# A change to a kernel

A Trainium2 kernel in Tile. Each change is traced through the code before it is run; then its result is given, and at the end why.

## The inputs

From the reference program:

~~~python
D_MODEL = 1024
BATCH = 1
SEQ = 1024
DEPTH = 1
HEAD_DIM = 64
ATTN_HEADS = 8
RWKV_HEADS = 8
ATTN_WIDTH = ATTN_HEADS * HEAD_DIM
RWKV_WIDTH = RWKV_HEADS * HEAD_DIM
MIX_WIDTH = ATTN_WIDTH + RWKV_WIDTH
DECAY_LORA = 64
ICLR_LORA = 64
GATE_LORA = 128
RWKV_COLS = 3 * RWKV_WIDTH + DECAY_LORA + ICLR_LORA + GATE_LORA
IN_COLS = 3 * ATTN_WIDTH + RWKV_COLS
DILATED_PATTERNS = ((128, 1), (512, 4), (2048, 16))
ATTN_BLOCK = 128
D_FF = -(-8 * D_MODEL // (3 * 256)) * 256
NORM_EPS = 1e-6
LNX_EPS = 64e-5
kernel_name = 'hymba_dilated_attn_rwkv7_swiglu'
_first_inputs = setup_inputs
_narrow_inputs = setup_inputs
~~~

The reference program's inputs, by name, type and shape:

~~~text
x: float32 [1, 1024, 1024]
norm1_g: float32 [1, 1024]
w_in: float32 [1, 1024, 3328]
q_norm_g: float32 [1, 64]
k_norm_g: float32 [1, 64]
attn_out_g: float32 [1, 512]
rwkv_mu: float32 [1, 1792]
w0: float32 [1, 512]
w2: float32 [1, 64, 512]
a0: float32 [1, 512]
a2: float32 [1, 64, 512]
g2: float32 [1, 128, 512]
k_k: float32 [1, 512]
k_a: float32 [1, 512]
r_k: float32 [1, 8, 64]
lnx_g: float32 [1, 512]
lnx_b: float32 [1, 512]
w_out: float32 [1, 1024, 1024]
norm2_g: float32 [1, 1024]
w_gate: float32 [1, 1024, 2816]
w_up: float32 [1, 1024, 2816]
w_down: float32 [1, 2816, 1024]
~~~

## The kernel

This version passes the check below. Parts that the changes do not touch are left out, as marked.

~~~python
import math
from contextlib import ExitStack
import concourse.bass as bass
import concourse.tile as tile
from concourse import mybir
from concourse._compat import with_exitstack
F32 = mybir.dt.float32
F32R = mybir.dt.float32r
AF = mybir.ActivationFunctionType
ALU = mybir.AluOpType
AX = mybir.AxisListType
PSUM = bass.MemoryType.PSUM
DRAM = bass.MemoryType.DRAM
S = 1024
D = 1024
KT = 8
DFF = 2816
NFF = DFF // 128
# ... lines 19 to 25 stand in the diff
NVAL = 3
NPT = 4
GLAT = 5
HOLD = {"DVE": 200}
PASSES = 2
LATER = 1
GPOOL = 3
# ... lines 33 to 38 stand in the diff
NFIX = C_MASK
LAG = {"PE": 200, "ACT": 145, "DVE": 140, "POOL": 65, "SP": 900}
OWN = {"PE": 0, "ACT": 100, "DVE": 130, "POOL": 95, "SP": 900}
def bc(ap, shape):
    return ap.broadcast_to(shape)
class Op:
    def __init__(self, eng, name, fn, a, k):
        self.eng, self.name, self.fn, self.a, self.k = eng, name, fn, a, k
class Lane:
    def __init__(self, kind, eng):
        self.kind, self.eng = kind, eng
    def __getattr__(self, name):
        fn = getattr(self.eng, name)
        return lambda *a, **k: Op(self.kind, name, fn, a, k)
class Wait:
    def __init__(self, *marks):
        self.marks = marks
class Mark:
    def __init__(self, mark):
        self.mark = mark
class Get:
    def __init__(self, kind="bank", n=None):
        self.kind, self.n = kind, n
class Free:
    def __init__(self, tag, kind="bank"):
        self.tag, self.kind = tag, kind
# ... lines 65 to 67 left out
class Flow:
    def __init__(self):
        self.now, self.clk, self.marks, self.streams = 0.0, {}, {}, []
        self.slots, self.keys, self.count, self.shared = {}, {}, {}, set()
        self.free, self.weights = {}, 0.0
    def tile(self, pool, shape, dtype, name, tag=None, bufs=1):
        tag = tag or name
        t = pool.tile(shape, dtype, name=name, tag=tag, bufs=bufs)
        n = self.count.get((id(pool), tag), 0)
        self.count[id(pool), tag] = n + 1
        self.keys[t.tensor.name] = id(pool), tag, n % bufs
        return t
    def add(self, rank, gen):
        s = Stream(gen, rank)
        s.t = self.now
        self.streams.append(s)
        self.streams.sort(key=lambda s: s.rank)
        return s
    def scan(self, op):
# ... lines 87 to 91 left out
        args = [("out" if i == 0 else "in", v) for i, v in enumerate(op.a)] + list(op.k.items())
# ... lines 93 to 98 left out
        if op.eng == "PE":
            if op.name == "transpose":
                op.cost, op.m = 110, 128
            else:
                n, m, k = size(op.k["out"]), size(op.k["lhsT"]), op.k["lhsT"].shape[0]
                passes = 1 if op.k["lhsT"].dtype != F32 else PASSES if max(m, k) <= 64 else 4
                op.cost, op.m = 0.4167 * n * passes + 3, m
        elif op.eng == "SP":
            op.cost = 0
            op.bytes = 4 * max(size(v) * v.shape[0] for k, v in aps)
        elif op.eng == "POOL":
            op.cost = (280 if op.k.get("op") == ALU.pow else 100) + 93 * ptr + n * (168 if op.k.get("op") == ALU.pow else
                                            {"tensor_tensor": 2.15, "tensor_copy": 3.4}.get(op.name, 1.1))
        elif op.eng == "ACT":
# ... lines 113 to 115 left out
    def advance(self, s):
        while s.head is None and not s.done:
# ... lines 118 to 125 left out
            elif isinstance(s.head, Free):
# ... lines 127 to 130 left out
    def ready(self, s):
# ... lines 132 to 136 left out
        if isinstance(op, Get):
            t, n = sorted(self.free[op.kind].values()), op.n or 1
            return t[n - 1] if len(t) >= n else None
        r = self.clk.get(op.eng, 0.0)
        if op.eng == "SP":
            r = max(r, self.clk.get("queues", 0.0) - 3000)
        for keys, which in ((op.rd, 0), (op.wr, 0), (op.wr, 1)):
            for k in keys:
                if k in self.slots:
                    for e, t in self.slots[k][which].items():
                        if e != op.eng or (e == "SP" and (keys is op.rd or which)):
                            r = max(r, t + LAG[e] + (60 if op.eng == "PE" else 0))
# ... lines 149 to 151 left out
    def issue(self, s, r):
# ... lines 153 to 156 left out
        if isinstance(op, Get):
            free = self.free[op.kind]
            s.gift = sorted(free, key=free.get)[:op.n or 1]
# ... lines 160 to 165 left out
        if op.eng == "SP":
# ... lines 167 to 169 left out
        else:
            if op.eng == "PE":
                start = max(start, self.weights + 0.833 * op.m)
                self.weights = start
            self.clk[op.eng] = end = start + op.cost
        for keys, which in ((op.rd, 1), (op.wr, 0)):
            for k in keys:
                self.slots.setdefault(k, ({}, {}))[which][op.eng] = end
        s.t = end + (LAG["SP"] if op.eng == "SP" else 0)
# ... lines 179 to 181 left out
    def run(self, until):
        while True:
            best = None
            for s in self.streams:
                self.advance(s)
            held = {}
            for s in self.streams:
                if s.done:
                    continue
                r = self.ready(s)
                if r is None:
                    continue
                if isinstance(s.head, Op):
                    eng = s.head.eng
                    if eng in held and max(r, self.now) + s.head.cost > held[eng]:
                        continue
                    if eng in HOLD and s.rank == 3.1 and self.now < r <= self.now + HOLD[eng]:
                        held[eng] = min(r, held.get(eng, r))
                if best is None or r < best[0]:
                    best = r, s
                    if r <= self.now:
                        break
            self.streams = [s for s in self.streams if not s.done]
            if all(s.done for s in until):
                return
            assert best, [(s.gen.__name__, s.head.marks) for s in self.streams if isinstance(s.head, Wait)]
            self.now = max(self.now, best[0])
            self.issue(best[1], best[0])
@with_exitstack
def hymba_kernel(ctx: ExitStack, tc: tile.TileContext, x, w_in, w2a2, g2, w_out, w_gate, w_up,
                 w_down, vecs, norm1_g, norm2_g, attn_out_g, lnx_g, lnx_b, cst, tab, out):
    nc = tc.nc
    ctx.enter_context(tc.manual_schedule())
    flow = Flow()
    ACT, DVE, POOL = Lane("ACT", nc.scalar), Lane("DVE", nc.vector), Lane("POOL", nc.gpsimd)
    PE, SP = Lane("PE", nc.tensor), Lane("SP", nc.sync)
    T = flow.tile
    const = ctx.enter_context(tc.tile_pool(name="const", bufs=1))
    psum = ctx.enter_context(tc.tile_pool(name="psum", bufs=1, space=PSUM))
    dram = ctx.enter_context(tc.tile_pool(name="dram", bufs=1, space=DRAM))
    flow.shared.add(id(psum))
    flow.free["bank"] = {f"bank{i}": 0.0 for i in range(4)}
    def bank(tag):
        return T(psum, [128, 512], F32, tag)
    cs = const.tile([128, NFIX], F32, name="cs")
    vc = const.tile([128, NV], F32, name="vc")
    ident = cs[:, C_ID:C_ID + 128]
    nhalf = const.tile([128, 16], F32, name="nhalf")
    omm = const.tile([128, 14], F32, name="omm")
    w0h = const.tile([128, 8], F32, name="w0h")
    kah = const.tile([128, 8], F32, name="kah")
    def col(i):
        return vc[:, i:i + 1]
    q_d = [dram.tile([512, S], F32, name=f"q{p}_d") for p in "hl"]
    k_d = [dram.tile([512, S], F32, name=f"k{p}_d") for p in "hl"]
# ... lines 237 to 242 stand in the diff
        yield ACT.activation(hi, src, AF.Copy)
        yield eng.tensor_tensor(out=lo, in0=src, in1=hi.bitcast(F32), op=ALU.subtract)
    def passes(hi_a, lo_a, hi_b, lo_b):
        return ((hi_a, hi_b), (hi_a, lo_b), (lo_a, hi_b))
    def transposes(ps, src, n=4):
        for j in range(n):
            yield PE.transpose(out=ps[:, j * 128:(j + 1) * 128], in_=src[:, j * 128:(j + 1) * 128], identity=ident)
    def transpose_split(src, hi, lo, gain=None):
        for g in range(2):
            if gain:
                yield from gain(g)
            tag = yield Get()
            ps = bank(tag)
            yield from transposes(ps, src[:, 512 * g:512 * g + 512])
            n = 4 // len(hi[g])
            for j, (h, l) in enumerate(zip(hi[g], lo[g])):
                yield from split(ps[:, 128 * n * j:128 * n * j + 128 * n].rearrange("p (k t) -> p k t", k=n), h, l)
            yield Free(tag)
    def mm3(out, a, b, asl, bsl, ks=range(KT)):
        n, last = 0, 3 * len(ks) - 1
        for x_, y_ in passes(*a, *b):
            for k in ks:
                yield PE.matmul(out=out, lhsT=x_[:, k, asl], rhs=y_[:, k, bsl], start=(n == 0), stop=(n == last))
                n += 1
    def row_rsqrt(rs, ss, xt, sq):
        yield ACT.activation(sq, xt, AF.Square, accum_out=ss)
        yield POOL.tensor_scalar(out=ss, in0=ss, scalar1=1.0 / D, scalar2=1e-6, op0=ALU.mult, op1=ALU.add)
        yield pow_rsqrt(rs, ss)
    def norm_T(pool, xt, xn, gbc, hi, lo, e):
        rs = T(pool, [128, 1], F32, f"nrs{e}")
        yield from row_rsqrt(rs, T(pool, [128, 1], F32, f"nss{e}"), xt, xn)
        yield DVE.scalar_tensor_tensor(out=xn, in0=xt, scalar=rs[:, 0:1], in1=gbc, op0=ALU.mult, op1=ALU.mult)
        yield from transpose_split(xn, hi, lo)
    px = tc.tile_pool(name="px", bufs=1)
    PX = px.__enter__()
    p1 = tc.tile_pool(name="p1", bufs=1)
    P1 = p1.__enter__()
    def inputs(h, q, n):
        if h:
            return [T(P1, [128, 4, HB], F32R, f"xn1{q}{n}")]
# ... lines 283 to 285 left out
    xin = [[[inputs(h, q, n) for n in "hl"] for q in range(2)] for h in range(2)]
    tc.swap_default_side()
    pr = tc.tile_pool(name="pr", bufs=1)
    PR = pr.__enter__()
    tc.swap_default_side()
    pw = tc.tile_pool(name="pw", bufs=1)
    PW = pw.__enter__()
# ... lines 293 to 299 left out
    Ssets = [[T(PR, [128, 128], F32, f"S{i}{p}") for p in range(2)] for i in range(2)]
# ... lines 301 to 304 left out
    gains = [bank("chain0"), bank("chain1")]
    nrs = PR.tile([128, 8], F32, name="nrs")
    def intake():
        grow = T(PR, [1, D], F32, "grow", tag="kb")
        for i in range(8):
            tag, bufs = ([("M", 3)] * 3 + [("VS", 2)] * 2 + [("ra", 3)] * 3)[i]
            xts[i] = T(PR, [128, D], F32, "xt", tag=tag, bufs=bufs)
# ... lines 312 to 331 left out
    def warm():
        z = T(PR, [128, HB], mybir.dt.bfloat16, "z", tag="kbT", bufs=2)
        yield POOL.memset(z, 0.0)
        ps = bank("mm1")
        for i in range(NWARM):
            yield PE.matmul(out=ps, lhsT=z[:, 0:128], rhs=z, start=(i == 0), stop=(i == NWARM - 1))
    def spread():
        ones = T(PR, [1, 128], F32, "ones", tag="Sp", bufs=2)
        yield POOL.memset(ones, 1.0)
        yield Wait("grow")
        for g in range(2):
            yield PE.matmul(out=gains[g], lhsT=ones, rhs=xts["grow"][:, 512 * g:512 * g + 512], start=True, stop=True)
        yield Mark("gains")
    def prepare():
        yield POOL.memset(nhalf, -0.5)
        yield Wait("vecs")
        yield DVE.tensor_scalar(out=omm, in0=vc[:, V_MU:V_MU + 14], scalar1=-1.0, scalar2=1.0, op0=ALU.mult, op1=ALU.add)
        yield DVE.tensor_scalar(out=w0h, in0=vc[:, V_W0:V_W0 + 8], scalar1=0.5, scalar2=None, op0=ALU.mult)
        yield DVE.tensor_scalar(out=kah[:, 0:4], in0=vc[:, V_KA:V_KA + 4], scalar1=0.5, scalar2=None, op0=ALU.mult)
        yield DVE.tensor_scalar(out=kah[:, 4:8], in0=vc[:, V_KA:V_KA + 4], scalar1=-0.5, scalar2=1.0, op0=ALU.mult, op1=ALU.add)
        for p in Ssets:
            for s in p:
                yield POOL.memset(s, 0.0)
        for t in Rb + Ub:
            yield POOL.memset(t, 0.0)
        for t in Vb:
            yield POOL.memset(t.rearrange("p c t -> p (c t)"), 0.0)
        yield Wait("constants")
        yield Mark("prepared")
    def squares():
        sq = T(PR, [128, D], mybir.dt.bfloat16, "xsq", tag="rx")
        for i in range(8):
            yield Wait(("xin", i), *([("x", 3)] if i >= 4 else []))
            yield from row_rsqrt(nrs[:, i:i + 1], T(PR, [128, 1], F32, "nss", bufs=2), xts[i], sq)
            yield Mark(("rs", i))
    def norms(e):
        for i in range(e, 8, 4):
            h, o = i // 4, 128 * (i % 4)
            xn = xts[i]
            yield Wait(("rs", i), "gains")
            def gain(g):
                xg = xn[:, 512 * g:512 * g + 512]
                yield DVE.scalar_tensor_tensor(out=xg, in0=xg, scalar=nrs[:, i:i + 1], in1=gains[g], op0=ALU.mult, op1=ALU.mult)
            yield from transpose_split(xn, *[[[t[:, :, o:o + 128] for t in xin[h][q][n]] for q in range(2)] for n in range(2)], gain)
# ... lines 376 to 393 left out
    weights, products = {}, {}
# ... lines 395 to 407 left out
    def load_in():
        for n in range(len(turns)):
            for q in range(2):
                yield Wait(("inraw", n, q))
                raw = raws.pop((n, q))
                if 2 * n + q >= 3:
                    yield Wait(("inused", 2 * n + q - 3))
                hi = T(PW, [128, 4, 128], F32R, "inhi", bufs=3)
                lo = T(PW, [128, 4, 128], F32R, "inlo", bufs=3)
# ... lines 417 to 433 stand in the diff
            for a, b in passes(*weights["in", n, q], *xin[h][q]):
                for k in range(4):
                    yield PE.matmul(out=products[u, h][:, c0:c1], lhsT=a[:, k, :], rhs=b[k * len(b) // 4][:, k % (4 // len(b)), c0:c1],
                                    start=(q == 0 and i == 0), stop=(q == 1 and i == 11))
                    i += 1
        users, m = {0: (0, 0)}, 1
        products[0, 0] = bank("mm0")
        for part in range(2):
            yield Wait(*[("x", 2 * part + i) for i in range(2)])
# ... lines 443 to 448 left out
        for n, (u, hs) in enumerate(turns[1:], 1):
            for q in range(2):
                yield Wait(("inw", n, q))
                for h in hs:
                    if q == 0:
                        mm = m % 2
                        yield Wait(*([("taken",) + users[mm]] if mm in users else []), *([("x", i) for i in range(4, 8)] if h else []))
                        products[u, h] = bank(f"mm{mm}")
# ... lines 457 to 463 left out
    def feed(h):
        for u, blk in enumerate(blocks):
            yield Wait(("in", u, h))
            ps = products[u, h]
            yield Wait("prepared", "constants")
            if blk in ("wa", "gl") or blk[0] == "rkv":
                c = 12 if blk == "wa" else 13 if blk == "gl" else blk[1]
                t = {"wa": wa, "gl": gl}[blk][h] if blk in ("wa", "gl") else T(PW, [128, HB], F32, f"stage{h}", bufs=2)
                yield ACT.activation(t, ps, AF.Copy, scale=omm[:, c:c + 1])
# ... lines 473 to 478 left out
                yield Mark(("taken", u, h))
# ... lines 480 to 485 left out
                elif blk == "gl":
                    yield ACT.activation(t, t, AF.Tanh, scale=0.5)
                    yield POOL.tensor_scalar(out=t, in0=t, scalar1=0.5, scalar2=0.5, op0=ALU.mult, op1=ALU.add)
# ... lines 489 to 492 left out
            elif blk[0] == "qk":
                _, which, g = blk
                hs = slice(h * HB, (h + 1) * HB)
# ... lines 496 to 500 left out
                yield ACT.activation(order_(qs), psc, AF.Copy, scale=col((V_QG, V_KG)[which]))
                yield Mark(("taken", u, h))
# ... lines 503 to 505 left out
                rs = T(PW, [128, 8], F32, f"rsf{h}")
                yield pow_rsqrt(rs, sm)
                if which == 0:
                    yield POOL.tensor_scalar(out=rs, in0=rs, scalar1=0.125, scalar2=None, op0=ALU.mult)
                ex = T(PW, [128, 8, 64], F32, f"exf{h}", tag=f"tmpf{h}")
                yield from head_spread(rs, ex)
                tag = yield Get()
                rb = bank(tag)
                yield from transposes(rb, ex.rearrange("p a b -> p (a b)"))
                yield DVE.tensor_tensor(out=qs, in0=qs, in1=rb, op=ALU.mult)
                yield Free(tag)
                qh = T(PW, [128, HB], F32R, f"qh{h}", tag=f"tmpf{h}")
                yield ACT.activation(qh, qs, AF.Copy)
                yield POOL.tensor_tensor(out=qs.bitcast(F32R), in0=qs, in1=qh.bitcast(F32), op=ALU.subtract)
                for i, t in enumerate((qh.bitcast(F32), qs)):
                    yield SP.dma_start((q_d, k_d)[which][i][128 * g:128 * g + 128, hs], t)
                yield Mark(("qk", which, g, h))
            else:
                g = blk[1]
                vf = T(PW, [128, HB], F32, f"vf{h}", tag=f"stage{h}", bufs=2)
                yield ACT.activation(tokens(vf), ps.rearrange("f (j p r) -> f j p r", j=4, r=4), AF.Copy)
                yield Mark(("taken", u, h))
                tag = yield Get()
                pt = bank(tag)
                yield from transposes(pt, vf)
                if (u, h) == turns[-1][0:1] + turns[-1][1]:
                    vo = [T(PW, [128, 2, 2, 2, 64], F32R, f"v{i}{h}", tag=t, bufs=3) for i, t in enumerate(("inhi", "inlo"))]
                else:
                    vo = [T(PW, [128, 2, 2, 2, 64], F32R, f"v{i}{h}", tag=f"stage{h}", bufs=2) for i in range(2)]
                for i, t in enumerate(vo):
                    yield from split(pt[:, 256 * i:256 * i + 256].rearrange("p (j e d) -> p j e d", j=2, e=2), t[:, :, :, 0, :], t[:, :, :, 1, :])
                yield Free(tag)
                for i, t in enumerate(vo):
                    rows = slice(h * HB + 256 * i, h * HB + 256 * i + 256)
                    yield SP.dma_start(v_d[rows, 256 * g:256 * g + 256].rearrange("(j p) c -> p j c", p=128),
# ... lines 541 to 548 left out
    def feature_sums(sm, sq):
        tag = yield Get()
        ps = bank(tag)
        yield from transposes(ps, sq)
        yield DVE.tensor_reduce(out=sm, in_=ps.rearrange("p (a d) -> p a d", d=64), axis=AX.X, op=ALU.add)
        yield Free(tag)
    def head_spread(rs, ex):
        yield ACT.activation(ex, bc(rs.rearrange("p (a b) -> p a b", b=1), [128, 8, 64]), AF.Copy)
    units = {}
    ulist = [(b, h) for b in range(4) for h in range(2)]
    def rt(name, shape, bufs=1, tag=None):
        return T(PR, shape, F32, name, tag=tag, bufs=bufs)
# ... lines 561 to 590 left out
    def keys():
        for n in range(8):
# ... lines 593 to 606 left out
            rs = rt("rs", [128, 8])
# ... lines 608 to 857 left out
    def post():
        def b8(t):
            return bc(t.rearrange("p (a b) -> p a b", b=1), [128, t.shape[1], 64])
        for n in range(8):
# ... lines 862 to 883 left out
            eng = POOL if n < 7 else DVE
            for j0, j1 in [(0, 4)] if n < 7 else [(0, 2), (2, 4)]:
                yield Wait(("chain", n) if j1 == 4 else ("chain half", n))
                Y, s1 = u["Y"][:, j0:j1], u["s1"][:, 2 * j0:2 * j1]
# ... lines 888 to 890 left out
                s2 = rt(f"s2{j0}", [128, 8])[:, 0:ni]
# ... lines 892 to 912 left out
                rows = slice(hf * HB + 128 * j0, hf * HB + 128 * j1)
# ... lines 914 to 926 left out
        for n, (hf, h) in enumerate(visits):
# ... lines 928 to 935 left out
        for n, (hf, h) in enumerate(visits):
# ... lines 937 to 994 left out
    def near(w, h, i0, sb):
        hf, g, e = i0 // 4, h // 2, h % 2
# ... lines 997 to 999 left out
        first = [0 if hf == 0 else 3 if i == 4 else 4 for i in (i0, i0 + 1)]
# ... lines 1001 to 1034 left out
        po, tagO = None, None
# ... lines 1036 to 1038 left out
        for m in range(ng + 1):
# ... lines 1040 to 1048 left out
            if m:
# ... lines 1050 to 1053 left out
                if po is None:
                    tagO = yield Get()
                    po = bank(tagO)
# ... lines 1057 to 1077 left out
        yield DVE.tensor_reduce(out=O[:, i0:i0 + 2, e, :], in_=po[:, 256:512].rearrange("p (t s d) -> p t d s", t=2, s=2), axis=AX.X, op=ALU.add)
        yield Free(tagO)
        if hf:
# ... lines 1081 to 1086 left out
            eng = POOL if g < GPOOL else DVE
# ... lines 1088 to 1093 left out
    def far(w, h, sb):
# ... lines 1095 to 1098 left out
        ps = bank(tag)
# ... lines 1100 to 1110 left out
        yield DVE.tensor_scalar(out=st[:, 0, :], in0=st[:, 0, :], scalar1=-1.0, scalar2=None, op0=ALU.mult)
# ... lines 1112 to 1115 left out
        yield DVE.tensor_tensor(out=bl, in0=bc(st.rearrange("p s (a r) -> p s a r", a=1), [128, 2, 4, 4]),
                                in1=bc(perm[:, 128:132].rearrange("p (b i a) -> p b i a", b=1, a=1), [128, 2, 4, 4]), op=ALU.mult)
        tag = yield Get()
        ps = bank(tag)
# ... lines 1120 to 1122 left out
        yield PE.matmul(out=pq[:, 0:32], lhsT=perm[:, 0:128], rhs=bl.rearrange("p s i r -> p (s i r)"), start=True, stop=True)
# ... lines 1124 to 1130 left out
        slot = yield Get("pt")
        pt = T(PA, [128, 2, 512], F32R, f"pt{slot}")
        yield ACT.activation(pt[:, 0, :], ps, AF.Copy)
        yield DVE.tensor_tensor(out=pt[:, 1, :], in0=ps, in1=pt[:, 0, :].bitcast(F32), op=ALU.subtract)
# ... lines 1135 to 1137 left out
        po = bank(tag2)
# ... lines 1139 to 1144 left out
        po = bank(tag2)
        yield from transposes(po, OT)
        yield DVE.tensor_reduce(out=Of, in_=po.rearrange("p (i s d) -> p i d s", i=4, s=2), axis=AX.X, op=ALU.add)
        yield Free(tag2)
        yield Mark(("values", h, "far"))
    def finish():
        yield SP.dma_start(agb, bc(attn_out_g, [128, 512]))
        parts = []
        for hf in range(2):
            parts += [(g, 4 * hf, 4 * hf + 4) for g in range(3)] + [(3, i, i + 1) for i in range(4 * hf, 4 * hf + 4)]
        for g, i0, i1 in parts:
# ... lines 1156 to 1161 left out
            if g < 3:
                sq = T(PA, [128, 8, 64], F32, "osq")
                yield POOL.tensor_tensor(out=sq, in0=Of, in1=Of, op=ALU.mult)
                yield DVE.tensor_reduce(out=sf, in_=sq, axis=AX.X, op=ALU.add)
            yield POOL.tensor_scalar(out=sf, in0=sf, scalar1=1.0 / 64, scalar2=None, op0=ALU.mult)
# ... lines 1167 to 1171 left out
            eng = POOL if g < 3 else DVE
            yield eng.tensor_tensor(out=Of, in0=Of, in1=bc(ro.rearrange("p (a b) -> p a b", b=1), [128, 2 * ni, 64]), op=ALU.mult)
            yield eng.tensor_tensor(out=Oc, in0=Oc, in1=bc(agb[:, 128 * g:128 * g + 128].rearrange("p (a t) -> p a t", a=1), [128, ni, 128]), op=ALU.mult)
            for i in range(i0, i1):
                yield Mark(("finish", g, i))
    flow.run(rwkv)
    flow.free["bank"].update(chain0=flow.now, chain1=flow.now)
    tc.swap_default_side()
    pr.__exit__(None, None, None)
    pacc = ctx.enter_context(tc.tile_pool(name="pacc", bufs=1, reuse_waits="tile"))
    po_ = tc.tile_pool(name="po", bufs=1, reuse_waits="tile")
# ... lines 1183 to 1185 left out
    acc = [T(pacc, [128, D], F32, f"acc{i}") for i in range(8)]
# ... lines 1187 to 1191 left out
    def fetch_wo():
        for m in range(16):
# ... lines 1194 to 1198 left out
            woraw[n, h] = raw = T(PO, [128, HB], F32, "woraw", bufs=NRAW)
            k = worder[n]
            yield SP.dma_start(raw, w_out[k * 128:(k + 1) * 128, h * HB:(h + 1) * HB])
            yield Mark(("woraw", n, h))
    def load_wo():
        for n, k in enumerate(worder):
            if n == 4:
                yield Wait(("outp", 0, 7))
            wo[k] = [T(PO, [128, D], F32R, f"wo{l}{k % 4}") for l in "hl"]
            for h in range(2):
                hs = slice(h * HB, (h + 1) * HB)
                yield Wait(("woraw", n, h))
                yield from split(woraw[n, h], wo[k][0][:, hs], wo[k][1][:, hs], POOL if n > 3 or h else DVE)
                yield Mark(("wosplit", n, h))
            yield Mark(("wo", k))
    def residual():
        for i in range(8):
            yield Wait(("mixed", 0, i), ("wo", 7))
            yield SP.dma_start(acc[i], x[i * 128:(i + 1) * 128, :])
# ... lines 1218 to 1224 left out
    def mix_T():
        for n, (r, i) in enumerate(steps):
# ... lines 1227 to 1232 left out
            tag = yield Get()
            ps = bank(tag)
            if r == 0:
                yield from transposes(ps, mixes[i], nk)
            else:
                for g in range(nk):
                    yield PE.transpose(out=ps[:, 128 * g:128 * g + 128], in_=outs[g][:, i].rearrange("p e d -> p (e d)"), identity=ident)
            if r == 0:
                yield from split(ps.rearrange("p (k t) -> p k t", k=4), mh, ml)
            else:
                yield from split(ps.rearrange("p (k r t) -> p k r t", k=4, r=4), *[t.rearrange("p k (t r) -> p k r t", r=4) for t in (mh, ml)])
            yield Free(tag)
            mixT[r, i] = mh, ml
            yield Mark(("mixed", r, i))
    def outproj():
        for n, (r, i) in enumerate(steps):
# ... lines 1249 to 1251 left out
            for hf in range(2):
                hs = slice(hf * HB, (hf + 1) * HB)
                if n:
                    yield Wait(("added",) + steps[n - 1] + (hf,))
                tag = yield Get()
                ps = bank(tag)
                sums[r, i, hf] = ps, tag
                m = 0
                for j, k in enumerate(ks):
                    yield Wait(("wo", k))
                    for a, w in ((mh, 0), (mh, 1), (ml, 0)):
                        yield PE.matmul(out=ps, lhsT=a[:, j, :], rhs=wo[k][w][:, hs], start=(m == 0), stop=(m == 3 * len(ks) - 1))
                        m += 1
                yield Mark(("osum", r, i, hf))
            yield Mark(("outp", r, i))
    def add_up():
        for r, i in steps:
            yield Wait(("residual", i))
            for hf in range(2):
                hs = slice(hf * HB, (hf + 1) * HB)
                yield Wait(("osum", r, i, hf))
                ps, tag = sums[r, i, hf]
# ... lines 1274 to 1285 stand in the diff
    flow.run(dense)
    pw.__exit__(None, None, None)
    p1.__exit__(None, None, None)
    flow.free["bank"].update(mm0=flow.now, mm1=flow.now)
    pa = tc.tile_pool(name="pa", bufs=1, reuse_waits="tile")
    PA = pa.__enter__()
    agb = T(PA, [128, 512], F32, "agb")
    perm = PA.tile([128, 132], F32, name="perm")
    stats = [[T(PA, [128, 8, 2], F32, f"{n}{g}") for n in ("den", "so")] for g in range(4)]
    flow.free["pt"] = {n: flow.now for n in range(NPT)}
    flow.free["sb"] = {n: flow.now for n in range(NSB)}
    attn = [flow.add(7.9, finish()), flow.add(7.6, value_load()), flow.add(7.6, tables())]
    attn += [flow.add(8.2 + 0.01 * w, attend(w)) for w in range(NW)]
    def first_round():
        yield Wait(("outp", 0, 7))
    attn.append(flow.add(30, first_round()))
    flow.run(attn)
# ... lines 1303 to 1406 stand in the diff
    import numpy as np
    p = np.arange(128)
    cst = np.zeros((128, NCST), np.float32)
    cst[:, C_ID:C_ID + 128] = np.eye(128)
    s, t = p[:, None] % 64, p[None, :] % 64
    cst[:, C_MASK:C_MASK + 128] = np.where(p[None, :] < 64, s <= t, s < t)
    cst[:, C_SCAN:C_SCAN + HB] = np.arange(HB)[None, :] % LC > 0
    cst[:, C_MERGE:C_MERGE + 32] = (p[:, None] % 32 >= 16) & (np.arange(32)[None, :] < 16)
    i, tt = np.arange(8)[None, :, None], np.arange(16)[None, None, :]
    cst[:, C_UINIT:C_UINIT + 128] = (8 * (p[:, None, None] // 64) + i == tt).reshape(128, 128)
# ... lines 1417 to 1423 left out
    mult = ((d >= 0) & (d <= 128)).astype(np.int64) + ((d >= 0) & (d <= 512) & (d % 4 == 0)) + ((d >= 0) & (d % 16 == 0))
# ... lines 1425 to 1427 left out
def _layout(inputs):
    import numpy as np
    a = {n: np.asarray(v) for n, v in inputs.items()}
    w = {n: a[n][0] for n in ("w_in", "g2", "w_out", "w_gate", "w_up", "w_down")}
# ... lines 1432 to 1440 left out
def kernel(**inputs):
# ... lines 1442 to 1447 left out
    args.append(nc.dram_tensor("out_0_dram", (S, D), F32, kind="ExternalOutput").ap())
# ... lines 1449 to 1451 left out
    return r.results[0]["out_0_dram"].reshape(1, S, D)
~~~

## The check

Each version is built for the chip and then run in the instruction-level simulator with its race detector on. The run must end, and the outputs must be finite and agree with the reference within bounds. A version can fail by a data race, a semaphore race, a deadlock, NaN or inf, wrong values, a read of memory that it has not written, or a refusal by the build. The simulator fills memory that was never written with NaN and refuses most reads of bytes that still belong to an earlier tile. Tile gives a tile its slot at its first write; tiles of one tag take their slots in the order in which the code first writes them, while other ready work may be reordered; a deadlock over slots is found when the kernel is built.

## Change 1, to the kernel above

~~~diff
--- before.py
+++ after.py
@@ -19,7 +19,6 @@
 HB = 512
 LC = 64
 NC8 = HB // LC
-GS = 2
 NW = 7
 NSB = 8
 NRAW = 5
@@ -33,6 +32,9 @@
 NFIRST = 3
 NWARM = 18
 NLAST = 2
+NA = 2
+NOPS = 5
+NFRAW = 6
 KAPPA = -0.5 * math.exp(-0.5)
 V_MU, V_W0, V_A0, V_KK, V_KA, V_RK, V_QG, V_KG, NV = 0, 14, 18, 22, 26, 30, 34, 35, 36
 C_ID, C_MASK, C_SCAN, C_MERGE, C_UINIT, C_PERM, NCST = 0, 128, 256, 768, 800, 928, 1060
@@ -237,6 +239,7 @@
     rkv_d = dram.tile([1536, S], F32, name="rkv_d")
     v_d = dram.tile([S, 1024], F32, name="v_d")
     mix_d = dram.tile([S, 512], F32, name="mix_d")
+    h_d = dram.tile([DFF, S], F32, name="h_d")
     def pow_rsqrt(o, i):
         return POOL.tensor_tensor(out=o, in0=i, in1=nhalf[:, 0:o.shape[1]], op=ALU.pow)
     def split(src, hi, lo, eng=DVE):
@@ -417,17 +420,6 @@
                 yield from split(raw, hi, lo, POOL)
                 weights["in", n, q] = hi, lo
                 yield Mark(("inw", n, q))
-    def load_weights(pool, srcs, name, rbufs=1, sbufs=2, eng=DVE):
-        for u, src in enumerate(srcs):
-            raw = T(pool, [128, KT, 128], F32, name + "raw", bufs=rbufs)
-            yield SP.dma_start(raw, src)
-            if u >= sbufs:
-                yield Wait((name, u - sbufs, 1))
-            hi = T(pool, [128, KT, 128], F32R, name + "hi", bufs=sbufs)
-            lo = T(pool, [128, KT, 128], F32R, name + "lo", bufs=sbufs)
-            yield from split(raw, hi, lo, eng)
-            weights[name, u] = hi, lo
-            yield Mark((name + "w", u))
     def inproj():
         def product(u, h, n, q, c0=0, c1=HB):
             i = 0
@@ -1274,12 +1266,53 @@
                 yield DVE.tensor_tensor(out=acc[i][:, hs], in0=ps, in1=acc[i][:, hs], op=ALU.add)
                 yield Free(tag)
                 yield Mark(("added", r, i, hf))
-    def norms2(e, ne, half, pool):
-        for i in range(4 * half + e, 4 * half + 4, ne):
-            o = 128 * (i % 4)
+    def norms2(e):
+        for i in range(e, 4, 2):
+            o = slice(128 * i, 128 * i + 128)
             yield Wait("g2", ("added", 1, i, 0), ("added", 1, i, 1))
-            xn = T(pool, [128, D], F32, f"nxn{e}")
-            yield from norm_T(pool, acc[i], xn, g2bc, *[[[t[half][:, 4 * q:4 * q + 4, o:o + 128]] for q in range(2)] for t in (xnh, xnl)], e)
+            xn = T(pf, [128, D], F32, f"nxn{e}")
+            yield from norm_T(pf, acc[i], xn, g2bc, *[[[ff[x][n][:, :, o]] for x in ("B11", "B21")] for n in range(2)], e)
+            yield Mark(("x2", i))
+    def combine(e):
+        for i in range(4 + e, 8, 2):
+            o = slice(128 * (i - 4), 128 * (i - 4) + 128)
+            yield Wait(("added", 1, i, 0), ("added", 1, i, 1), ("x2", 2 + e))
+            xn = T(pf, [128, D], F32, f"nxn{e}")
+            rs = T(pf, [128, 1], F32, f"nrs{e}")
+            yield from row_rsqrt(rs, T(pf, [128, 1], F32, f"nss{e}"), acc[i], xn)
+            yield DVE.scalar_tensor_tensor(out=xn, in0=acc[i], scalar=rs[:, 0:1], in1=g2bc, op0=ALU.mult, op1=ALU.mult)
+            tags = yield Get(n=2)
+            ps = [bank(t) for t in tags]
+            for q in range(2):
+                yield from transposes(ps[q], xn[:, 512 * q:512 * q + 512])
+            p12, p22 = [p.rearrange("p (k t) -> p k t", k=4) for p in ps]
+            (h11, l11), (h21, l21), (h22, l22) = [[t[:, :, o] for t in ff[x]] for x in ("B11", "B21", "B22")]
+            (h1, l1), (h2, l2), (h3, l3), (h4, l4) = [[t[:, :, o] for t in ff[x]] for x in ("T1", "T2", "T3", "T4")]
+            tt = T(pf, [128, 2, 4, 128], F32, f"tt{e}", tag=f"nxn{e}")
+            t1, t2 = tt[:, 0], tt[:, 1]
+            yield Wait(("x2", i - 1))
+            t3, t4 = [T(pf, [128, 4, 128], F32, f"t{j}") for j in (3, 4)]
+            def less(o_, a_, b_, eng=DVE):
+                return eng.tensor_tensor(out=o_, in0=a_, in1=b_, op=ALU.subtract)
+            yield less(t1, p12, h11.bitcast(F32))
+            yield POOL.tensor_tensor(out=t1, in0=t1, in1=l11.bitcast(F32), op=ALU.subtract)
+            yield ACT.activation(h22, p22, AF.Copy)
+            yield ACT.activation(t3, p22, AF.Copy)
+            yield DVE.tensor_tensor(out=t3, in0=t3, in1=p12, op=ALU.subtract)
+            yield less(t2, p22, t1)
+            yield less(l22, p22, h22.bitcast(F32))
+            for t in tags:
+                yield Free(t)
+            yield ACT.activation(h1, t1, AF.Copy)
+            yield ACT.activation(h3, t3, AF.Copy)
+            yield POOL.tensor_tensor(out=t4, in0=h21.bitcast(F32), in1=t2, op=ALU.subtract)
+            yield less(l1, t1, h1.bitcast(F32))
+            yield ACT.activation(h2, t2, AF.Copy)
+            yield DVE.tensor_tensor(out=t4, in0=t4, in1=l21.bitcast(F32), op=ALU.add)
+            yield less(l3, t3, h3.bitcast(F32), POOL)
+            yield less(l2, t2, h2.bitcast(F32))
+            yield ACT.activation(h4, t4, AF.Copy)
+            yield less(l4, t4, h4.bitcast(F32))
             yield Mark(("x2", i))
     ph3 = [flow.add(3.8, fetch_wo()), flow.add(7.4, load_wo()), flow.add(7.5, mix_load()), flow.add(7.7, residual()), flow.add(7.7, mix_T()),
            flow.add(7.8, add_up()), flow.add(9.5, outproj())]
@@ -1303,104 +1336,206 @@
     pa.__exit__(None, None, None)
     px.__exit__(None, None, None)
     pf = ctx.enter_context(tc.tile_pool(name="pf", bufs=1, reuse_waits="tile"))
-    wgv = w_gate.rearrange("(k p) c -> p k c", p=128)
-    wuv = w_up.rearrange("(k p) c -> p k c", p=128)
-    ffsrc = [w[:, :, f * 128:(f + 1) * 128] for f in range(NFF) for w in (wgv, wuv)]
-    xnh, xnl = [T(pf, [128, KT, HB], F32R, f"x2h{h}") for h in range(2)], [T(pf, [128, KT, HB], F32R, f"x2l{h}") for h in range(2)]
+    wv = [w.rearrange("(q k p) c -> q p k c", q=2, p=128) for w in (w_gate, w_up)]
+    ff = {x: [T(pf, [128, 4, HB], F32R, f"{x}{n}") for n in "hl"] for x in ("B11", "B21")}
     g2bc = T(pf, [128, D], F32, "g2bc")
     def load_g2():
         yield SP.dma_start(g2bc, bc(norm2_g, [128, D]))
         yield Mark("g2")
+    def fresh(name, tag=None):
+        return T(pf, [128, 4, 128], F32, name, tag=tag)
+    fraws, nop, fops = {}, [0], {}
+    pieces = [(p, 0, q) for p in range(NA) for q in range(2)] + [(p, 1, q) for p in range(NA) for q in range(2)]
+    pieces += [(p, r, q) for p in range(NA, NFF) for r in range(2) for q in range(2)]
+    blocks2 = [(th, f, j, "down") for th in range(2) for f in range(NFF) for j in range(3)]
+    rawlist = pieces + blocks2
+    def fetch_ff():
+        for n, key in enumerate(rawlist):
+            if n >= NFRAW:
+                yield Wait(("rawfree", rawlist[n - NFRAW]))
+            raw = T(pf, [128, 4, 128], F32, "fraw", bufs=NFRAW)
+            if n < len(pieces):
+                p, r, q = key
+                yield SP.dma_start(raw, wv[r][q][:, :, p * 128:(p + 1) * 128])
+            else:
+                th, f, j = key[0:3]
+                flat = raw.rearrange("p k t -> p (k t)")
+                if j == 0:
+                    yield Wait(("h", f, th))
+                    yield SP.dma_start(flat, h_d[f * 128:(f + 1) * 128, th * HB:(th + 1) * HB])
+                else:
+                    yield SP.dma_start(flat, w_down[f * 128:(f + 1) * 128, (j - 1) * HB:j * HB])
+            fraws[key] = raw
+            yield Mark(("raw", key))
+    def operand(key, src, eng):
+        n = nop[0]
+        nop[0] += 1
+        if n >= NOPS:
+            yield Wait(("opused", n - NOPS))
+        hi = T(pf, [128, 4, 128], F32R, "oph", bufs=NOPS)
+        lo = T(pf, [128, 4, 128], F32R, "opl", bufs=NOPS)
+        yield from split(src, hi, lo, eng)
+        fops[key] = hi, lo, n
+        yield Mark(("op", key))
+    def prepare_ff():
+        def first(p):
+            for q in range(2):
+                yield Wait(("raw", (p, 0, q)))
+                yield from operand((p, ("A11", "A12")[q]), fraws[p, 0, q], POOL)
+        for p in range(NA):
+            yield from first(p)
+        for p in range(NFF):
+            yield Wait(*[("raw", (p, r, q)) for r in range(2) for q in range(2)])
+            a11, a12, a21, a22 = [fraws[p, r, q] for r in range(2) for q in range(2)]
+            if p >= NA:
+                yield from operand((p, "A11"), a11, POOL)
+            s1 = fresh("sw1")
+            yield POOL.tensor_tensor(out=s1, in0=a21, in1=a22, op=ALU.add)
+            s2 = fresh("sw2")
+            yield DVE.tensor_tensor(out=s2, in0=s1, in1=a11, op=ALU.subtract)
+            yield from operand((p, "S2"), s2, DVE)
+            if p >= NA:
+                yield from operand((p, "A12"), a12, POOL)
+            s3 = fresh("sw3")
+            yield POOL.tensor_tensor(out=s3, in0=a11, in1=a21, op=ALU.subtract)
+            yield Mark(("rawfree", (p, 0, 0)))
+            yield Mark(("rawfree", (p, 1, 0)))
+            yield from operand((p, "S3"), s3, DVE)
+            yield from operand((p, "S1"), s1, DVE)
+            yield from operand((p, "A22"), a22, POOL)
+            yield Mark(("rawfree", (p, 1, 1)))
+            s4 = fresh("sw4", "sw3")
+            yield DVE.tensor_tensor(out=s4, in0=a12, in1=s2, op=ALU.subtract)
+            yield Mark(("rawfree", (p, 0, 1)))
+            yield from operand((p, "S4"), s4, DVE)
+        for key in blocks2:
+            yield Wait(("raw", key))
+            yield from operand(key, fraws[key], DVE)
+            yield Mark(("rawfree", key))
     flow.add(7, load_g2())
-    first = [flow.add(8.05, norms2(e, 2, 0, pf)) for e in range(2)]
-    flow.add(20, load_weights(pf, ffsrc, "ff", rbufs=2))
+    first = [flow.add(8.05, norms2(e)) for e in range(2)]
+    flow.add(20, fetch_ff())
+    flow.add(20.5, prepare_ff())
     flow.run(ph3 + first)
     tc.swap_default_side()
     po_.__exit__(None, None, None)
     tc.swap_default_side()
     PG = ctx.enter_context(tc.tile_pool(name="pg", bufs=1, reuse_waits="tile"))
-    flow.add(8.05, norms2(0, 2, 1, pf))
-    flow.add(8.05, norms2(1, 2, 1, PG))
-    hsplit, downs = {}, {}
+    ff.update({x: [T(PG, [128, 4, HB], F32R, f"{x}{n}") for n in "hl"] for x in ("B22", "T1", "T2", "T3", "T4")})
+    for e in range(2):
+        flow.add(8.05, combine(e))
+    banks2 = {}
+    plan = [(p, x) for x in ("P1", "P2") for p in range(NA)]
+    for p in range(NFF):
+        plan += [(p, x) for x in ("P1", "P6", "P2", "P7", "P5", "P4", "P3") if p >= NA or x not in ("P1", "P2")]
+    terms = {"P1": ("A11", "B11", "a", None), "P2": ("A12", "B21", "a", "s1"), "P3": ("S4", "B22", "d", "C22"),
+             "P4": ("A22", "T4", "c", "u3"), "P5": ("S1", "T1", "d", None), "P6": ("S2", "T2", "b", None), "P7": ("S3", "T3", "c", None)}
     def ffproj():
-        for u, h in [(u, h) for h in range(2) for u in range(2)] + [(u, h) for u in range(2, 2 * NFF) for h in range(2)]:
-            yield Wait(("ffw", u), *([("fftaken", u - 1, h)] if u else [("x2", i) for i in range(4 * h, 4 * h + 4)]))
-            tag = yield Get()
-            ps = bank(tag)
-            yield from mm3(ps, weights["ff", u], (xnh[h], xnl[h]), slice(0, 128), slice(0, HB))
-            products["ff", u, h] = ps, tag
-            yield Mark(("ff", u, h))
+        for p, x in plan:
+            w, b, acc_, taken = terms[x]
+            yield Wait(("op", (p, w)), *[("x2", i) for i in (range(4) if b in ("B11", "B21") else range(4, 8))])
+            if taken:
+                yield Wait((taken, p))
+                ps = banks2[p, acc_][0]
+            else:
+                tag = yield Get()
+                ps = bank(tag)
+                banks2[p, acc_] = ps, tag
+            wh, wl, n = fops[p, w]
+            i = 0
+            for a_, b_ in passes(wh, wl, *ff[b]):
+                for k in range(4):
+                    yield PE.matmul(out=ps, lhsT=a_[:, k, :], rhs=b_[:, k, :], start=(i == 0 and not taken), stop=(i == 11), skip_group_check=True)
+                    i += 1
+            yield Mark(("opused", n))
+            yield Mark((x, p))
+    sg0, s1s = {}, {}
+    def gates():
+        for x, p in [(x, p) for x in range(2) for p in range(NA)] + [(x, p) for p in range(NA, NFF) for x in range(2)]:
+            yield Wait((("P1", "P2")[x], p))
+            ps, tag = banks2[p, "a"]
+            if x == 0:
+                if p >= NA:
+                    yield Wait(("u2", p - NA))
+                s1s[p] = T(PG, [128, HB], F32, "first", bufs=NA)
+                yield ACT.activation(s1s[p], ps, AF.Copy)
+                yield Mark(("s1", p))
+            else:
+                if p >= NA:
+                    yield Wait(("h", p - NA, 0))
+                sg0[p] = T(PG, [128, HB], F32, "sg0", bufs=NA)
+                yield ACT.activation(sg0[p], ps, AF.Silu)
+                yield Free(tag)
+                yield Mark(("sg0", p))
     def hidden():
-        for f in range(NFF):
-            sg = T(PG, [128, S], F32, "sg")
-            for h in range(2):
-                yield Wait(("ff", 2 * f, h))
-                yield ACT.activation(sg[:, h * HB:(h + 1) * HB], products["ff", 2 * f, h][0], AF.Silu)
-                yield Free(products["ff", 2 * f, h][1])
-                yield Mark(("fftaken", 2 * f, h))
-            if f >= 2 * GS:
-                yield Wait(("down", f // GS - 2))
-            hh = T(PG, [128, S], F32R, "hh", bufs=2 * GS)
-            hl = T(PG, [128, S], F32R, "hl", bufs=2 * GS)
-            for h in range(2):
-                hs = slice(h * HB, (h + 1) * HB)
-                yield Wait(("ff", 2 * f + 1, h))
-                yield DVE.tensor_tensor(out=sg[:, hs], in0=products["ff", 2 * f + 1, h][0], in1=sg[:, hs], op=ALU.mult)
-                yield Free(products["ff", 2 * f + 1, h][1])
-                yield Mark(("fftaken", 2 * f + 1, h))
-                yield from split(sg[:, hs], hh[:, hs], hl[:, hs])
-            hsplit[f] = hh, hl
-            yield Mark(("h", f))
-    def load_down():
-        for f in range(NFF):
-            raw = T(PG, [128, D], F32, "wdraw")
-            yield SP.dma_start(raw, w_down[f * 128:(f + 1) * 128, :])
-            if f >= 2 * GS - 1:
-                yield Wait(("down", (f - 2 * GS + 1) // GS))
-            dh = T(PG, [128, D], F32R, "dh", bufs=2 * GS - 1)
-            dl = T(PG, [128, D], F32R, "dl", bufs=2 * GS - 1)
-            yield from split(raw, dh, dl)
-            downs[f] = dh, dl
-            yield Mark(("d", f))
+        def plus(o, p, name, other):
+            return DVE.tensor_tensor(out=o, in0=banks2[p, name][0], in1=other, op=ALU.add)
+        for p in range(NFF):
+            rows = slice(p * 128, (p + 1) * 128)
+            yield Wait(("P6", p), ("s1", p), *[("x2", i) for i in range(4, 8)])
+            uu = T(pf, [128, 2, HB], F32, "uu", tag="nxn0")
+            u2, u3 = uu[:, 0, :], uu[:, 1, :]
+            yield plus(u2, p, "b", s1s[p])
+            yield Free(banks2[p, "b"][1])
+            yield Mark(("u2", p))
+            yield Wait(("P7", p))
+            yield plus(u3, p, "c", u2)
+            yield Mark(("u3", p))
+            yield Wait(("P5", p))
+            up1 = T(pf, [128, 2, HB], F32, "up1", tag="nxn1")
+            c22, c12 = up1[:, 0, :], up1[:, 1, :]
+            yield plus(c22, p, "d", u3)
+            yield Mark(("C22", p))
+            yield Wait(("P4", p), ("sg0", p))
+            c21 = T(pf, [128, HB], F32, "up0", tag="g2bc")
+            yield plus(c21, p, "c", u2)
+            yield Free(banks2[p, "c"][1])
+            yield POOL.tensor_tensor(out=c21, in0=c21, in1=sg0[p], op=ALU.mult)
+            yield SP.dma_start(h_d[rows, 0:HB], c21)
+            yield Mark(("h", p, 0))
+            yield Wait(("P3", p))
+            yield plus(c12, p, "d", u2)
+            yield Free(banks2[p, "d"][1])
+            yield ACT.activation(c12, c12, AF.Silu)
+            yield DVE.tensor_tensor(out=c22, in0=c22, in1=c12, op=ALU.mult)
+            yield SP.dma_start(h_d[rows, HB:S], c22)
+            yield Mark(("h", p, 1))
+    downs = {}
     def down():
-        m, tags = 0, None
-        for g in range(NFF // GS):
-            fs = range(g * GS, (g + 1) * GS)
-            for f in fs:
-                yield Wait(("h", f), ("d", f))
-            if not tags:
-                tags = yield Get(n=2)
-            for i in range(8):
-                ts = slice(i * 128, (i + 1) * 128)
+        yield Wait(("P3", NFF - 1))
+        for th in range(2):
+            for f in range(NFF):
+                h, d0, d1 = [(th, f, j, "down") for j in range(3)]
+                for i in range(4):
+                    for hf, d in enumerate((d0, d1)):
+                        if i == 0:
+                            yield Wait(("op", h), ("op", d))
+                        if f == 0:
+                            tag = yield Get()
+                            downs[th, i, hf] = bank(tag), tag
+                        m = 0
+                        for a_, b_ in passes(*fops[h][0:2], *fops[d][0:2]):
+                            yield PE.matmul(out=downs[th, i, hf][0], lhsT=a_[:, i, :], rhs=b_.rearrange("p k t -> p (k t)"),
+                                            start=(f == 0 and m == 0), stop=(f == NFF - 1 and m == 2), skip_group_check=True)
+                            m += 1
+                        if f == NFF - 1:
+                            yield Mark(("dsum", th, i, hf))
+                for key in (h, d0, d1):
+                    yield Mark(("opused", fops[key][2]))
+    def finals():
+        for th in range(2):
+            for i in range(4):
+                j = 4 * th + i
                 for hf in range(2):
                     cs_ = slice(hf * HB, (hf + 1) * HB)
-                    if m >= 2:
-                        yield Wait(("added", m - 2))
-                    po = bank(tags[m % 2])
-                    n = 0
-                    for f in fs:
-                        for a, b in passes(*hsplit[f], *downs[f]):
-                            yield PE.matmul(out=po, lhsT=a[:, ts], rhs=b[:, cs_], start=(n == 0), stop=(n == 3 * GS - 1))
-                            n += 1
-                    products["down", m] = po
-                    yield Mark(("dsum", m))
-                    m += 1
-            yield Mark(("down", g))
-    def accumulate():
-        m = 0
-        for g in range(NFF // GS):
-            for i in range(8):
-                for hf in range(2):
-                    cs_ = slice(hf * HB, (hf + 1) * HB)
-                    yield Wait(("dsum", m))
-                    yield DVE.tensor_tensor(out=acc[i][:, cs_], in0=products["down", m], in1=acc[i][:, cs_], op=ALU.add)
-                    yield Mark(("added", m))
-                    m += 1
-                    if g == NFF // GS - 1 and (hf or i == 7):
-                        cs_ = cs_ if i == 7 else slice(0, D)
-                        yield SP.dma_start(out[i * 128:(i + 1) * 128, cs_], acc[i][:, cs_])
-    flow.run([flow.add(21, load_down()), flow.add(22, hidden()),
-              flow.add(23, accumulate()), flow.add(24, down()), flow.add(25, ffproj())])
+                    yield Wait(("dsum", th, i, hf))
+                    ps, tag = downs[th, i, hf]
+                    yield DVE.tensor_tensor(out=acc[j][:, cs_], in0=ps, in1=acc[j][:, cs_], op=ALU.add)
+                    yield Free(tag)
+                    if hf or j == 7:
+                        cs_ = cs_ if j == 7 else slice(0, D)
+                        yield SP.dma_start(out[j * 128:(j + 1) * 128, cs_], acc[j][:, cs_])
+    flow.run([flow.add(21, gates()), flow.add(22, hidden()), flow.add(22.5, finals()), flow.add(24, down()), flow.add(25, ffproj())])
 _INS = ["x", "w_in", "w2a2", "g2", "w_out", "w_gate", "w_up", "w_down", "vecs", "norm1_g", "norm2_g",
         "attn_out_g", "lnx_g", "lnx_b", "cst", "tab"]
 def _constants():
~~~

### Trace

1. The diff, hunk by hunk.
 - Constants: `GS` goes; `NA = 2`, `NOPS = 5`, `NFRAW = 6` come.
 - `h_d`, a DRAM tile [2816, 1024].
 - `load_weights` is removed.
 - `norms2` covers token tiles 0 to 3; `combine` covers 4 to 7 and writes B22 and T1 to T4. Tags are `nxn{e}`, `nrs{e}`, `nss{e}`, `t3`, `t4`.
 - `fetch_ff`, `operand`, `prepare_ff`: tags `fraw` (6), `oph`/`opl` (5), `sw1` to `sw3`.
 - `ffproj`, `gates`, `hidden`: PSUM accumulators a, b, c, d; tags `first`, `sg0`, and `nxn0`, `nxn1`, `g2bc` reused.
 - `down`, `finals`: eight banks per token half.

2. Is the algebra right? A11, A12 are gate for K halves 0 and 1; A21, A22 are up. `prepare_ff` gives S1=A21+A22, S2=S1-A11, S3=A11-A21, S4=A12-S2. `combine` gives T1=B12-B11, T2=B22-T1, T3=B22-B12. It also forms `h21 - t2 + l21` = B21-T2, the opposite sign from the usual T4. Then u2=P1+P6, u3=u2+P7, c22=u3+P5. Bank c ends as P7+P4, so c21=u2+P7+P4, right with the reversed T4. Bank d ends as P5+P3, so c12=u2+P5+P3. Bank a ends as P1+P2, which is C11. Gate halves are C11 and C12, up halves C21 and C22; the products pair `sg0` with c21 and silu(c12) with c22. Correct.

3. Layout. `"(q k p) c -> q p k c"` gives K = 512q+128k+p. `transpose_split` takes columns 512g and writes four k blocks into B11 or B21, with one view per g, so n=4 and shapes are [128,4,128]. `combine` transposes q=0 to p12 and q=1 to p22. Offset 128(i-4) pairs token i-4 with token i. Agreement holds.

4. Are B11 and B21 written before `combine` reads them? For e=0, i=4 and 6 need tiles 0 and 2, and `("x2", 2 + e)` is x2 2, after norms2(0) did both. For e=1 it is x2 3, after tiles 1 and 3. Closed.

5. Tag `nxn{e}`: `tt` is first written after the eight transposes of `xn` are issued. The next `xn` follows `less(l2...)`. `t3`/`t4` have one slot across both streams; `Wait(("x2", i - 1))` orders them 4, 5, 6, 7, with i=4 waiting on x2 3 from norms2(1). i=5 may hold two banks while waiting for x2 4. The two combine streams hold at most four banks and `ffproj` at most two a banks at that point, since P6 waits for x2 4..7 before its `Get`. Four original tags plus chain0/1 and mm0/1 make eight. No cycle.

6. `uu`, `up1` and `up0` take `nxn0`, `nxn1` and `g2bc`. `hidden` first waits on x2 4..7, so all users of those tags are issued. Sizes are 4 KiB, 4 KiB and 2 KiB in 4 KiB slots. Next trip: `uu` is rewritten after `plus(c12, ...)`, the last read of u2; `up1` and `up0` after their DMAs are issued, whose reads Tile tracks.

7. Operands legal? Each DVE op in `combine` has at most one PSUM input: p12 with h11, t3 with p12, p22 with t1, p22 with h22. POOL touches, among others, t1, l11, h21, t2, t3, h3, c21 and sg0, all SBUF. `plus` has one PSUM input. PSUM's rules in the Trainium skill (GpSimd never touches it, one PSUM input for VectorE) hold.

8. Accumulation. P1 has start at i=0; P2 has no start and adds after ACT copied P1. P4 follows `("u3", p)`; P3 follows `("C22", p)`. Does anything clear the bits between? The Trainium skill's PSUM page says a `first_mm` clears only its own bank and quadrants, that `stop` has no effect on the bits, and that a synchronised read in mid-group is allowed. Each accumulator owns a bank until `Free`, and Free follows the last read (after silu for a, u2 for b, c21 for c, c12 for d). Closed.

9. `fraw`: order is (0,0,0),(0,0,1),(1,0,0),(1,0,1),(0,1,0),(0,1,1),(1,1,0),(1,1,1), then p=2. p=0 needs entries 0,1,4,5, all in the first six. Entries 6 and 7 wait for 0 and 1, freed in p=0. Entries 8..11 wait for 2,3 (freed in p=1, which needs 6,7) and 4,5. A middle trip, p=10: entries 40..43 wait for 34..37, all of p=8 or 9. Each rawfree follows the last read: a11, a21 after s3; a22 after its split; a12 after s4. No cycle.

10. Operands. n0..3 are A11, A12 of p=0 and 1; n4 S2, n5 S3, n6 S1, n7 A22, n8 S4. Consumption is n0, n2, n1, n3, then 4..8. n8 waits on opused 3, which needs P2 of p=1, which needs s1 1, which `gates` gives early. From p=2 production A11,S2,A12,S3,S1,A22,S4 equals P1,P6,P2,P7,P5,P4,P3. `sw1`, `sw2`, `sw3` are each last read before their next first write. Closed.

11. `first` for p≥2 waits u2 p-2, the last read of `s1s[p-2]`; `sg0` waits `("h", p-2, 0)`, after its multiply. Both have two slots. Does that lock? s1 p waits sg0 p-1, which needs h p-3; each wait points to earlier work.

12. Down: h is [features, 512 tokens]; `a_[:, i, :]` is 128 tokens and rhs is 512 columns. `h_d` is read after `("h", f, th)`, same DRAM tile, and Tile puts the DMA completion wait. Block f uses operands k..k+2; k+5 waits opused k, marked at f's end, while f+1 needs k+3..k+5. `down` starts after the last P3 and gets eight banks one by one; `hidden` and `gates` free theirs independently. For th=1 each Get is served by `finals`. acc rows 4th+i, and stores cover every half once.

13. Space, near the limit. pf: B tiles 32768, g2bc 4096, nxn 8192, t3/t4 4096, fraw 12288, ops 20480, sw 6144 = 88064, small tiles 128. PG: ten × 8192 = 81920, `first` 4096, `sg0` 4096 = 90112. acc 32768. const about 864. Sum 211936 against about 212,800: about 900 bytes spare. Lines after `po_` are left out and could hold a small tile in pacc. Beside po, pf shrank from about 100 KiB to 86.

14. `load_weights` leaves no printed caller, `GS` no printed user. `skip_group_check=True` is a builder argument whose handling is not printed.

15. Weighing: no fault was found. The riskiest new access is P4 or P3 accumulating into a bank that DVE has just read; `terms` with `yield Wait((taken, p))` closes it. What remains is the narrow space total. The forecast is a pass.

Verdict before the run: it passes the check (chance of passing: 84 in 100).

### Result

The version passed the check.

## Why change 1 passed

A near version deadlocked:

~~~text
DeadlockException: Deadlock detected!
Tile fraw_9797 (needed by I-9798, InstDMACopy from kernel.py::183) is waiting for a slot of tag 'fraw' (without tag= or offset=, a tile's tag is its name) of pool 'pf' (bufs=6); all of that tag's slots are held by fraw_9292, fraw_9296, fraw_9301, fraw_9317, fraw_9505, fraw_9681.
Tile t3_9599 (needed by I-9623, InstActivation from kernel.py::183) is waiting for a slot of tag 't3' (without tag= or offset=, a tile's tag is its name) of pool 'pf' (bufs=1); all of that tag's slots are held by t3_9585.
If the tiles on a line above must be live at the same time, raise bufs= for their tag or give some of them another tag.
[cut]
~~~

From that version to this one:

~~~diff
--- before.py
+++ after.py
@@ -1291,4 +1291,5 @@
             tt = T(pf, [128, 2, 4, 128], F32, f"tt{e}", tag=f"nxn{e}")
             t1, t2 = tt[:, 0], tt[:, 1]
+            yield Wait(("x2", i - 1))
             t3, t4 = [T(pf, [128, 4, 128], F32, f"t{j}") for j in (3, 4)]
             def less(o_, a_, b_, eng=DVE):
~~~

The easiest place to break is `combine`. Both streams create `t3` and `t4`, whose tags in `pf` have one slot each. `yield Wait(("x2", i - 1))` stands before those tiles are made, and `("x2", i)` is marked only after `less(l4, t4, ...)`, the last reader of `t4`; the last reader of `t3` is earlier. So tiles 4, 5, 6 and 7 take the slots in turn, every reader of one tile being issued before the next tile's first write.

The near version lacks only that line, and `t3_9599` waits for the slot held by `t3_9585`. The waiting InstActivation I-9623 is likely `ACT.activation(t3, p22, AF.Copy)`. The holder's own later ScalarE work, such as `ACT.activation(h3, t3, AF.Copy)`, likely stands behind it on the same in-order queue, so the slot is never released. The `fraw_9797` line is likely a consequence: readers of the six held raw tiles sit behind stalled engines. The message gives the slot facts; the cycle through ScalarE is inferred.

The rule comes from the code and the message: with one slot and a fixed order on the engines, no reader of the old tile may stand behind the next tile's first write, or behind work that waits for that write. The added wait closes no loop, since tile 4 waits on `norms2` and each later tile on its predecessor.

The trace in hindsight. The forecast was right. Step 5 decided it: it saw that `t3`/`t4` have one slot across both streams and quoted the wait that orders them. It did not say what would happen without that wait, and step 15 ranked the P4/P3 accumulation as the riskiest access, while the near run broke at the slots of step 5. Recounted, step 13 gives 88064 + 128 + 90112 + 32768 + 864 = 211936 bytes, about 900 below a limit of about 212,800. The result settles two open doubts for this build: the space, which rested on left-out lines after `po_`, and `skip_group_check=True` in step 14. PSUM accumulation after a mid-group read is confirmed in the simulator only; a chip run is not run.

To carry over. When two interleaved streams under a manual schedule share a one-slot tag, check that the second stream's first write is issued only after the first stream's last reader, and that the wait enforcing this stands before the tile's first write.
